# A change to a kernel

A Trainium2 kernel in raw Bass. Each change is traced through the code before it is run; then its result is given, and at the end why.

## The inputs

From the reference program:

~~~python
D_MODEL = 1024
BATCH = 1
SEQ = 512
DEPTH = 2
DEC_BATCH = 8
DEC_SEQ = 1
PAST_LEN = 2048
PAGE_SIZE = 128
N_MIXERS = 2
N_NSA_LAYERS = (DEPTH + 1) // 2
N_GLA_LAYERS = DEPTH // 2
NSA_HEADS = 16
NSA_HEAD_DIM = D_MODEL // NSA_HEADS
NSA_KV_HEADS = 4
NSA_GROUP = NSA_HEADS // NSA_KV_HEADS
NSA_Q_COLS = NSA_HEADS * NSA_HEAD_DIM
NSA_KV_COLS = 2 * NSA_KV_HEADS * NSA_HEAD_DIM
NSA_GATE_OFF = NSA_Q_COLS + 3 * NSA_KV_COLS
NSA_PROJ = NSA_GATE_OFF + 3 * NSA_HEADS
CMP_BLK = 64
SEL_BLK = 64
N_SEL = 16
WINDOW = 512
WIN_Q_BLK = 128
SEL_Q_BLK = 32
ATTN_SCALE = NSA_HEAD_DIM ** -0.5
ROPE_THETA = 10000.0
NEG_INF = -1e30
SEL_FORCE = 1e4
GLA_HEADS = 4
GLA_DK = D_MODEL // 2
GLA_DV = D_MODEL
GLA_DK_HEAD = GLA_DK // GLA_HEADS
GLA_DV_HEAD = GLA_DV // GLA_HEADS
GLA_RANK = 16
GLA_TAU = 16.0
GLA_CHUNK = 32
GLA_SCALE = GLA_DK_HEAD ** -0.5
GLA_PROJ = 2 * GLA_DK + 2 * GLA_DV + GLA_RANK
D_FF = -(-8 * D_MODEL // (3 * 256)) * 256
DN_ALPHA = (2.0 * DEPTH) ** 0.25
~~~

The reference program's inputs, by name, type and shape:

~~~text
x_prompt: float32 [1, 512, 1024]
x_sample: float32 [8, 1, 1024]
cache_cmp_kv: float32 [1, 160, 128, 2, 4, 64]
cache_slc_kv: float32 [1, 160, 128, 2, 4, 64]
cache_win_kv: float32 [1, 8, 512, 2, 4, 64]
state_gla: float32 [1, 8, 4, 128, 256]
page_table: int32 [8, 16]
nsa_w_in: float32 [1, 1024, 2608]
nsa_b_gate: float32 [1, 48]
nsa_pe_cmp: float32 [1, 64, 2, 64]
nsa_w_cmp1: float32 [1, 64, 2, 64, 64]
nsa_w_cmp2: float32 [1, 2, 64, 64]
nsa_w_out: float32 [1, 1024, 1024]
gla_w_in: float32 [1, 1024, 3088]
gla_w_gate2: float32 [1, 16, 512]
gla_b_gate2: float32 [1, 512]
gla_norm_g: float32 [1, 1024]
gla_w_out: float32 [1, 1024, 1024]
ffn_w_gu: float32 [2, 1024, 5632]
ffn_w_down: float32 [2, 2816, 1024]
ln_g: float32 [2, 2, 1024]
ln_b: float32 [2, 2, 1024]
~~~

## The kernel

This version passes the check below. Parts that the changes do not touch are left out, as marked.

~~~python
from collections import namedtuple
from contextlib import ExitStack
import numpy as np
import concourse.bass as bass
from concourse import mybir
ALU = mybir.AluOpType
ACT = mybir.ActivationFunctionType
AX = mybir.AxisListType
F32 = mybir.dt.float32
F32R = mybir.dt.float32r
I32 = mybir.dt.int32
BF16 = mybir.dt.bfloat16
U32 = mybir.dt.uint32
P = 128
D_MODEL = 1024
KT = D_MODEL // P
SEQ = 512
TILES = SEQ // P
NB = 8
NTOK = SEQ + NB
# ... lines 21 to 24 left out
PAGES = PAST // PAGE
N_POOL = 160
HEADS = 16
G = 4
R = 4
D = 64
BLK = 64
WIN = 512
# ... lines 33 to 42 left out
GH = 4
CH = 32
# ... lines 45 to 59 left out
class Semaphores:
    def __init__(self, nc):
        self.nc, self.all = nc, []
    def new(self, name):
        self.all.append(self.nc.alloc_semaphore(name))
# ... lines 65 to 77 left out
def phase_project(nc, io, ps, xT, X, S, cst):
    RAWS, SLOTS = RAW, 3
# ... lines 80 to 89 left out
    with ExitStack() as ctx:
        def sb(name, shape, dt=F32):
            return ctx.enter_context(nc.sbuf_tensor(name, shape, dt))
        def sem(name):
            return cst["sems"].new(name)
        raw = cst["raw"]
        high, low = sb("pw_high", [P, SLOTS, KT, P], F32R), sb("pw_low", [P, SLOTS, KT, P], F32R)
# ... lines 97 to 108 left out
        w_in = [sem("pw_in%d" % s) for s in range(RAWS)]
# ... lines 110 to 149 left out
        def _(sp):
# ... lines 151 to 153 left out
            for u in range(NU):
                if u >= RAWS:
                    sp.wait_ge(low_done, u - RAWS + 1)
                if u < QT:
                    j, r = u // R, u % R
                    for a in range(2):
                        sp.dma_start(raw[:, u % RAWS, :, 64 * a:64 * a + 64], Wq[:, :, j, a, r, :])\
                            .then_inc(w_in[u % RAWS], 16)
                else:
                    sp.dma_start(raw[:, u % RAWS], W[:, :, column(u):column(u) + P]).then_inc(w_in[u % RAWS], 16)
# ... lines 164 to 172 left out
            sp.dma_start(raw[:, NU % RAWS, :, 0:48], W[:, :, 2560:2608]).then_inc(w_in[NU % RAWS], 16)
# ... lines 174 to 189 left out
        def _(pool):
# ... lines 191 to 194 left out
            def take_low(u):
                pool.wait_ge(high_done, u + 1)
                nc.gpsimd.tensor_tensor(low[:, u % SLOTS], raw[:, u % RAWS], high[:, u % SLOTS].bitcast(F32),
                                        ALU.subtract).then_inc(low_done, 1)
            def x_low(n):
# ... lines 200 to 202 left out
                nc.gpsimd.tensor_tensor(X[1][part], xT[part], X[0][part].bitcast(F32), ALU.subtract).then_inc(xl_done, 1)
# ... lines 204 to 223 left out
        def _(pe):
# ... lines 225 to 279 left out
            pe.wait_ge(w_in[NU % RAWS], arrived(NU))
# ... lines 281 to 288 left out
        def _(act):
            def round_high(u):
                if u >= SLOTS:
                    act.wait_ge(proj_done, u - SLOTS + 1)
                act.wait_ge(w_in[u % RAWS], arrived(u))
                nc.scalar.copy(high[:, u % SLOTS], raw[:, u % RAWS]).then_inc(high_done, 1)
# ... lines 295 to 298 left out
            for n in range(2 * NT):
# ... lines 300 to 304 left out
                nc.scalar.copy(X[0][part], xT[part]).then_inc(xh_done, 1)
            for u in range(1, SLOTS):
                round_high(u)
            for u in range(NU):
# ... lines 309 to 316 left out
                nc.scalar.copy(halves(target(u)), ps[:, 2 * (u % 2):2 * (u % 2) + 2, 0:HALF]).then_inc(raw_done, 1)
# ... lines 318 to 329 left out
        def _(dve):
# ... lines 331 to 363 left out
            for a in range(2):
                own = slice(64 * a, 64 * a + 64)
# ... lines 366 to 376 left out
def phase_compress(nc, io, ps, S, cst):
# ... lines 378 to 382 left out
    NALL = NB * PAGES * G + XC
# ... lines 384 to 391 left out
    with ExitStack() as ctx:
        def sb(name, shape, dt=F32):
            return ctx.enter_context(nc.sbuf_tensor(name, shape, dt))
# ... lines 395 to 402 left out
        MAXC = COLS + XC
        other, pre, sig = (nc.alloc_sbuf_tensor_at("c_" + n, [P, 2, MAXC], F32,
                                                   offset=cst["raw_at"] + 8 * NALL + 8 * MAXC * i)
                           for i, n in enumerate(("other", "pre", "sig")))
        rows_sp, rows_act, rows_sw = ([sem("rows_%s%d" % (n, s)) for s in range(2)] for n in ("sp", "act", "sw"))
# ... lines 408 to 462 left out
        def _(act):
# ... lines 464 to 467 left out
            for n, (c, p) in enumerate(UN):
                own = slice(64 * c, 64 * c + 64)
                k = COLS + extra(n)
                if n == len(UN) - 1:
                    act.wait_ge(cst["cmp_out"], 16 * 4)
                    for g in range(G):
                        act.wait_ge(sT_done, g // 2 + 1)
                        nc.scalar.copy(sT[:, g], ps[:, 4 + g, :]).then_inc(sT_ready, 1)
# ... lines 476 to 482 left out
                nc.scalar.activation(sig[own, :, 0:k], pre[own, :, 0:k], ACT.Sigmoid).then_inc(sig_done, 1)
                read_ahead(act, n + 3, 1)
        @block.vector
        def _(dve):
# ... lines 487 to 501 left out
            def prompt_softmax():
# ... lines 503 to 511 left out
                nc.vector.tensor_tensor(sp_[:], sp_[:], mx[:].unsqueeze(2).to_broadcast([P, NP4, NPB]),
                                        ALU.subtract).then_inc(e_ready, 1)
# ... lines 514 to 524 left out
            for n, (c, p) in enumerate(UN):
# ... lines 526 to 529 left out
                own, far = slice(64 * c, 64 * c + 64), slice(64 - 64 * c, 128 - 64 * c)
# ... lines 531 to 540 left out
                if p == 0:
                    nc.vector.tensor_copy(other[own, 0, COLS:COLS + 1], bank[far, 0, COLS:COLS + 1]).then_inc(bias_done, 1)
# ... lines 543 to 545 left out
                nc.vector.tensor_copy(other[own, :, 0:k], bank[far, :, 0:k]).then_inc(other_done, 1)
# ... lines 547 to 550 left out
                nc.vector.scalar_tensor_tensor(out=pre[own, :, 0:k], in0=bank[own, :, 0:k], scalar=pe_bias[own],
                                               in1=other[own, :, 0:k], op0=ALU.add, op1=ALU.add).then_inc(pre_done, 1)
# ... lines 553 to 556 left out
                nc.vector.tensor_tensor(hid[own, :, p * COLS:(p + 1) * COLS], pre[own, :, 0:COLS],
                                        sig[own, :, 0:COLS], ALU.mult).then_inc(hid_done, 1)
# ... lines 559 to 626 left out
    kind, q, s = step
# ... lines 628 to 631 left out
        at = [(q * QB + b) * PAGES + s * SUBP + m for b in batches for m in range(SUBP)]
# ... lines 633 to 652 left out
def phase_cmp_attention(nc, io, ps, S, cst):
    NPB = SEQ // BLK
    COLS = NB * PAGES * G
    with ExitStack() as ctx:
        def sb(name, shape, dt=F32):
            return ctx.enter_context(nc.sbuf_tensor(name, shape, dt))
# ... lines 659 to 731 left out
        def _(act):
            act.wait_ge(pT_done, 1)
            nc.scalar.copy(pT[:], ps[:, 3, :].rearrange("p (t q) -> p t q", t=TILES))
            nc.scalar.copy(vn[:], ps[:, 7, :].rearrange("p (c q) -> p c q", c=4)).then_inc(pT_ready, 1)
# ... lines 736 to 776 left out
def phase_attention(nc, io, ps, X, S, cst, next_units):
# ... lines 778 to 793 left out
    def width(n):
        return (UN[n][1] + 1) * P
# ... lines 796 to 823 left out
    ORDER = []
# ... lines 825 to 835 left out
    dealt, ORDER, held, pair_open = ORDER, [], [], False
# ... lines 837 to 857 left out
    for at, x in enumerate(ORDER):
# ... lines 859 to 861 left out
        kind, n, f = step
# ... lines 863 to 867 left out
    with ExitStack() as ctx:
        def sb(name, shape, dt=F32):
            return ctx.enter_context(nc.sbuf_tensor(name, shape, dt))
# ... lines 871 to 893 left out
        at = S["qT_at"] + NPG * P * 4
# ... lines 895 to 910 left out
        def own(a):
# ... lines 912 to 1122 left out
        def _(act):
# ... lines 1124 to 1133 left out
            def out_high(n):
                p, t, _ = UN[n]
                act.wait_ge(o_done, n // 2 + 1)
                nc.scalar.copy(X[0][:, p, t * P:(t + 1) * P], o_raw[:, n // 2 % 2]).then_inc(o_high, 1)
# ... lines 1138 to 1155 left out
        def _(dve):
# ... lines 1157 to 1164 left out
            def gate(n):
# ... lines 1166 to 1252 left out
            for step in ORDER:
# ... lines 1254 to 1258 left out
                if kind == "qk" and 2 <= n < U + 2:
                    gate(n - 2)
# ... lines 1261 to 1271 left out
                    take_out(n)
Unit = namedtuple("Unit", "W col k0 kc src what m first last dst")
Final = namedtuple("Final", "y gain shift sums mean var std")
FOLD = 256
# ... lines 1276 to 1282 stand in the diff
def gate_up_units(W, h0, nh):
    return [Unit(W, (h0 + m + up * FT) * P, 0, KT, "x", ("gate", "up")[up], m, True, True, None)
            for m in range(nh) for up in range(2)]
def down_units(W, h0, nh):
    return [Unit(W, m * P, h0, nh, "h", "res", m, h0 == 0, h0 + nh == FT, None) for m in range(KT)]
class Walk:
    def __init__(self, stages, bounds):
        self.units, self.passes, self.norms, self.first = [], [], [], []
        for s, (units, head, tail) in enumerate(stages):
            at = len(self.units)
            self.units += units
            self.first.append(at)
            n = len(units)
            self.passes += [(at + i, hf) for hf in range(2) for i in range(head)]
            self.passes += [(at + i, hf) for i in range(head, n - tail) for hf in range(2)]
            for hf in range(2):
                self.passes += [(at + i, hf) for i in range(n - tail, n)]
                if s in bounds:
                    self.norms.append((bounds[s], hf, len(self.passes) - 1))
        self.n = len(self.passes)
        self.end = {p: i for i, p in enumerate(self.passes)}
        kinds = [self.units[u].what for u, _ in self.passes]
        self.kind = kinds
# ... lines 1306 to 1318 left out
def folded_product(nc, bank, high, low, parts, k, n, at=None):
    at = k if at is None else at
    nc.tensor.matmul(bank[:, 0:2 * FOLD].rearrange("p (a n) -> p a n", a=2), high, parts[2][:, :, at, 0:FOLD],
                     start=(k == 0), stop=False)
    return nc.tensor.matmul(bank[:, FOLD:2 * FOLD], low, parts[0][:, at, 0:FOLD], start=False, stop=(k == n - 1))
def paired(t):
    return isinstance(t.W, tuple)
def load_unit(sp, raw, w_in, u, t):
    if paired(t):
        for a in range(2):
            for j in range(2):
                sp.dma_start(raw[64 * a:64 * a + 64, u % RAW, R * j:R * j + R],
                             t.W[a][:, j, :, t.col:t.col + P]).then_inc(w_in[u % RAW], 16)
    else:
        sp.dma_start(raw[:, u % RAW, 0:t.kc], t.W[:, t.k0:t.k0 + t.kc, t.col:t.col + P]).then_inc(w_in[u % RAW], 16)
def phase_trunk(nc, io, ps, cst, name, xT, X, H, stages, bounds, store, early=0, cast=0, begun=0, moved=None, then=None):
    walk = Walk(stages, bounds)
    units, passes, norms = walk.units, walk.passes, walk.norms
    NU, NPASS, NNORM = len(units), walk.n, len(norms)
    if store is not None:
        NNORM -= 2
        before_last, first_half = norms[NNORM - 1][2], norms[NNORM][2]
        norms = norms[:NNORM]
# ... lines 1342 to 1354 stand in the diff
        sg, h = sb("silu", [P, 4, NTOK - FOLD]), sb("h", [P, 4, NTOK - FOLD])
        whole = sb("whole", [P, 2, FOLD])
        high_done, low_done, mm_done = sem("w_high"), sem("w_low"), sem("mm")
        silu_done, out_done, hh_done, hl_done = sem("silu"), sem("out"), sem("h_high"), sem("h_low")
        dve_own, gate_sum = sem("dve_own"), sem("gate_sum")
# ... lines 1360 to 1363 left out
            sem(n) for n in ("ytr", "y_sum", "y_mean", "y_sq", "y_std", "y_rstd", "y_part", "y_done", "y_tabs", "y_out"))
        block = ctx.enter_context(nc.Block())
        def arrived(u):
# ... lines 1367 to 1376 stand in the diff
            else:
                eng.wait_ge(low_done, u + 1 - cast)
        def last_in(s):
            return max(u for u in range(NU) if (u + TURN) % RING == s)
        def width(hf):
            return SPLIT[hf][1] - SPLIT[hf][0]
# ... lines 1383 to 1385 left out
            return [n for n in walk.norm_at(i, after) if n < NNORM]
        def y_bank(t, f):
            return (6, 6, 6, 0, 2)[t] + f
# ... lines 1389 to 1397 stand in the diff
            if i < begun:
                eng.wait_ge(cst["pre_mm"], i + 1)
            else:
                eng.wait_ge(mm_done, i + 1 - begun)
# ... lines 1402 to 1410 left out
        def _(sp):
# ... lines 1412 to 1414 left out
            for u, t in enumerate(units):
                if u < early:
                    continue
                if u >= RAW:
                    split(sp, u - RAW)
                load_unit(sp, raw, w_in, u, t)
# ... lines 1421 to 1438 left out
        def _(pool):
            def take_low(u):
                k = units[u].kc
                pool.wait_ge(high_done, u + 1 - cast)
                nc.gpsimd.tensor_tensor(low(u)[:, 0:k], raw[:, u % RAW, 0:k], high(u)[:, 0:k].bitcast(F32),
                                        ALU.subtract).then_inc(low_done, 1)
            for i in range(-1, NPASS):
                for n in norm_at(i, 5):
                    c = cols(norms[n][1])
                    for k in range(KT):
                        pool.wait_ge(xh_done, n * KT + k + 1)
                        nc.gpsimd.tensor_tensor(X[1][:, k, c], xT[:, k, c], X[0][:, k, c].bitcast(F32),
                                                ALU.subtract).then_inc(xl_done, 1)
# ... lines 1452 to 1454 left out
            if then is not None:
                for u in range(AHEAD):
                    pool.wait_ge(cst["pre_high"][then[0]], u + 1)
                    nc.gpsimd.tensor_tensor(cst["w_low"][:, u], raw[:, u], cst["w_high"][:, u].bitcast(F32),
                                            ALU.subtract).then_inc(cst["pre_low"][then[0]], 1)
        @block.tensor
        def _(pe):
# ... lines 1462 to 1495 left out
            for i, (u, hf) in enumerate(passes):
# ... lines 1497 to 1504 left out
                if i < begun:
                    continue
                if hf == 0 or (u, 0) in passes[0:begun]:
                    split(pe, u)
                if i >= STAT:
                    j = i - STAT
                    if walk.kind[j] == "gate":
# ... lines 1512 to 1515 left out
                for k in range(t.kc):
                    at = t.k0 + k if t.src == "x" else k
                    if t.src == "h" and t.m == 0:
                        pe.wait_ge(hl_done, walk.hidden_at(u, k, hf))
                    if i in fresh:
# ... lines 1521 to 1527 stand in the diff
                    ins = nc.tensor.matmul(psum(i), low(u)[:, k, :], a[0][:, at, c], start=False, stop=(k == t.kc - 1))
                ins.then_inc(mm_done, 1)
            for n, (_, _, e) in enumerate(norms):
# ... lines 1531 to 1538 left out
        def _(act):
            def round_high(u):
                k = units[u].kc
                if u >= RING:
                    made(act, walk.end[(u - RING, 1)])
                act.wait_ge(w_in[u % RAW], arrived(u))
                nc.scalar.copy(high(u)[:, 0:k], raw[:, u % RAW, 0:k]).then_inc(high_done, 1)
            def silu(i):
                g, w = walk.gates[i], width(passes[i][1])
                if passes[i][1] == 0:
# ... lines 1549 to 1555 left out
            def hidden_high(i):
# ... lines 1557 to 1559 left out
                nc.scalar.copy(H[0][:, units[u].m, cols(hf)], h[:, j % 4, 0:width(hf)]).then_inc(hh_done, 1)
# ... lines 1561 to 1581 left out
            for i in range(-1, NPASS):
# ... lines 1583 to 1599 left out
                for n in norm_at(i, 4):
                    w, c = width(norms[n][1]), cols(norms[n][1])
# ... lines 1602 to 1604 left out
                    nc.scalar.activation(sd[:, 0:w], ps[:, STAT + 1, 0:w], ACT.Sqrt, bias=cst["eps"][:])\
                        .then_inc(std_done, 1)
                    for k in range(KT + 1):
                        if k < KT:
                            shift_of(n, k)
                        if k:
                            act.wait_ge(normed, n * KT + k)
                            nc.scalar.copy(X[0][:, k - 1, c], xT[:, k - 1, c]).then_inc(xh_done, 1)
            if then is not None:
                for u in range(AHEAD):
                    made(act, walk.end[(last_in(u), 1)])
                    act.wait_ge(cst["w_in"][then[0]][u], 16)
                    nc.scalar.copy(cst["w_high"][:, u], raw[:, u]).then_inc(cst["pre_high"][then[0]], 1)
            if store is not None:
                turned(2)
                turned(3)
                deviation(2)
                turned(4)
                deviation(3)
# ... lines 1624 to 1635 stand in the diff
                nc.vector.tensor_scalar(store.mean[r, t:t + 1], store.sums[r, t, 0:1], store.sums[r, t, 1:2],
                                        -1.0 / D_MODEL, ALU.add, ALU.mult).then_inc(y_mean, 1)
            def normed_by_token(t):
# ... lines 1639 to 1651 left out
            for i, (u, hf) in enumerate(passes):
                t, w, c = units[u], width(hf), cols(hf)
                if t.what == "gate" and hf == 0:
# ... lines 1655 to 1659 left out
                elif t.what == "up":
# ... lines 1661 to 1674 left out
                    nc.vector.tensor_tensor(H[1][:, t.m, c], h[:, j % 4, 0:w], H[0][:, t.m, c].bitcast(F32),
                                            ALU.subtract).then_inc(hl_done, 1)
# ... lines 1677 to 1705 left out
                for n in norm_at(i, 1):
                    w, c = width(norms[n][1]), cols(norms[n][1])
                    dve.wait_ge(mean_done, n + 1)
                    for q in range(2):
                        x = xT[:, 4 * q:4 * q + 4, c]
                        nc.vector.tensor_tensor(x, x, wide(ps[:, STAT, 0:w], 4), ALU.subtract).then_inc(centred, 1)
# ... lines 1712 to 1737 left out
def phase_gla(nc, io, ps, xT, X, T, cst, r_units, next_units):
    NT = len(ROWS)
    NCH = SEQ // CH
    CPT = P // CH
    SS, EARLY, LOW0, LM = 6, 3, 3072, 32
    SLOTS = CPT + 1
    NR = len(r_units)
    KV = [(t, hp) for t in range(TILES) for hp in range(2)]
# ... lines 1746 to 1748 left out
    ORDER = [("low", 0), ("pass", 0), ("zs", 0)]
# ... lines 1750 to 1754 left out
    for b in range(NB):
# ... lines 1756 to 1761 left out
        if b in (0, 1, 3, 4, 6):
            ORDER.append(("pass", 8 + (0, 1, 3, 4, 6).index(b)))
        if b:
            ORDER.append(("so", b - 1))
    ORDER += [("pass", 13), ("so", NB - 1), ("sfin", 0), ("att", 0), ("att", 1)]
    for t in range(TILES):
        ORDER.append(("kv", 2 * t))
        if t:
            ORDER += [("rec", t - 1), ("norm", t - 1)]
        else:
# ... lines 1772 to 1778 stand in the diff
            ORDER += [("pass", 15), ("silu", 0)]
        if 1 <= t < TILES - 1:
            ORDER.append(("att", t + 1))
        ORDER += [("o", t), ("sq", t)]
# ... lines 1783 to 1789 stand in the diff
    for step in ORDER:
        if step == ("kv", 2):
            banks = (0, 1, 6, 7)
        FILL[step] = n
        for f in range(fills(step)):
            at = banks[n % len(banks)]
            BANK.append((at, used.get(at, 0)))
            used[at] = used.get(at, 0) + 1
            n += 1
    with ExitStack() as ctx:
        def sb(name, shape, dt=F32):
# ... lines 1801 to 1810 stand in the diff
        st = nc.alloc_sbuf_tensor_at("g_state", [P, SLOTS, GH, 256], F32, offset=ep_at)
        lowT = nc.alloc_sbuf_tensor_at("g_lowT", [P, NTOK], F32, offset=ep_at)
        wg = nc.alloc_sbuf_tensor_at("g_w_gate2", [P, 512], F32, offset=ep_at + 2080)
        wl = cst["w_low_rank"]
        ends = sb("ends", [P, GH, NCH])
        ki = lb
        ks = a[:].rearrange("p h n -> p (h n)")[:, 0:GH * SEQ].rearrange("p (h n) -> p h n", h=GH)
        ksn = z[:].rearrange("p h n -> p (h n)")[:, 0:GH * SEQ].rearrange("p (t h n) -> p t h n", t=TILES, h=GH)
        att_at = nc.sbuf_base
        att = sb("att", [P, 2, GH, P])
        HI, LO = slice(0, NB), slice(32, 32 + NB)
        vs = nc.alloc_sbuf_tensor_at("g_vs", [32 + NB, D_MODEL], F32R, offset=att_at)
        pick = nc.alloc_sbuf_tensor_at("g_pick", [32 + NB, NB, P], F32R, offset=ep_at + 4 * 2 * GH * SEQ)
        mask, reset = sb("mask", [P, P], I32), sb("reset", [P, SEQ])
        sst_at = nc.sbuf_base
        early = sb("s_state", [P, EARLY, GH, 256])
        late = nc.alloc_sbuf_tensor_at("g_s_late", [P, SS - EARLY, GH, 256], F32, offset=T["o_at"] + 4096)
        sst = [early[:, i] for i in range(EARLY)] + [late[:, i] for i in range(SS - EARLY)]
        on = nc.alloc_sbuf_tensor_at("g_on", [P, 2, GH, 256], F32, offset=sst_at)
        osn = sb("osn", [P, 256])
        ssq, rs = sb("ssq", [P, NT, GH]), sb("rs", [P, NT, GH])
        raw, w_in = cst["raw"], cst["w_in"]["g"]
        high, low = cst["w_high"], cst["w_low"]
# ... lines 1834 to 1837 left out
        high_done, low_done, mm_done, r_act, r_dve = (sem(n) for n in ("high", "low", "mm", "r_act", "r_dve"))
        fill_done, fill_out = sem("fill"), {i: sem("fill_out%d" % i) for i in (0, 1, 6, 7)}
        soft, logsig, lb_ready, ep_done, ends_done, d_ready, as_done, q_ready, en_done, k_ready, ed_done, ks_ready = (
            sem(n) for n in ("soft", "logsig", "lb", "ep_done", "ends", "d", "as_done", "q_scaled", "en", "k_scaled", "ed",
                             "ks_scaled"))
        spread, decayed, s_done, so_done, so_out = (sem(n) for n in ("spread", "decayed", "s_done", "so", "so_out"))
        kv_done, st_done, att_zero = sem("kv"), sem("st"), sem("att_zero")
        pick_ready, vs_done, vs_split, qd_zero, qd_ready, vs_zero = (sem(n) for n in ("pick", "vs_done", "vs_split", "qd_zero", "qd", "vs_zero"))
        squared, std, rstd, silu, xh_done, xl_done, s_squared, s_std, s_rstd, sxh_done = (
            sem(n) for n in ("squared", "std", "rstd", "silu", "xh", "xl", "s_squared", "s_std", "s_rstd", "sxh"))
        ach, vch = sem("achain"), sem("vchain")
        block = ctx.enter_context(nc.Block())
        q, k = T["qk"][:, 0:GH, 0:SEQ], T["qk"][:, GH:2 * GH, 0:SEQ]
# ... lines 1851 to 1856 stand in the diff
            at, n = BANK[FILL[step] + f]
            eng.wait_ge(fill_out[at], n + 1)
        def evicted(eng, i):
# ... lines 1860 to 1863 left out
        def split(eng, u):
            if u < AHEAD:
                eng.wait_ge(cst["pre_low"]["g"], u + 1)
            else:
                eng.wait_ge(low_done, u + 1 - AHEAD)
        def filled(eng, step, f=0):
            eng.wait_ge(fill_done, FILL[step] + f + 1)
        def left(ins, step, f=0):
            ins.then_inc(fill_out[bank(step, f)], 1)
        def width(i):
            lo, hi = G_SPLIT[PASSES[i][1]]
            return hi - lo
        def cols(t):
            return slice(t * P, t * P + ROWS[t])
        def arrived(u):
            return 16 * (u // RAW + 1)
        @block.sync
        def _(sp):
# ... lines 1882 to 1886 left out
            for u in range(RAW, RAW + AHEAD):
                split(sp, u - RAW)
                load_unit(sp, raw, w_in, u, r_units[u])
# ... lines 1890 to 1893 left out
            for u in range(RAW + AHEAD, NR):
                split(sp, u - RAW)
                load_unit(sp, raw, w_in, u, r_units[u])
            filled(sp, ("vt", 1 + 2 * TILES))
# ... lines 1898 to 1903 left out
                    sp.wait_ge(s_out[b % SS], 16 * (b // SS + 1))
                    sp.wait_ge(so_done, b + 1)
                    state_in(b + SS)
# ... lines 1907 to 1912 stand in the diff
                sp.wait_ge(s_out[s], 16 * len(range(s, NB, SS)))
            sp.wait_ge(p_out, 16)
        @block.gpsimd
        def _(pool):
            def take_low(u):
                pool.wait_ge(high_done, u + 1 - AHEAD)
                nc.gpsimd.tensor_tensor(low[:, u % AHEAD], raw[:, u % RAW], high[:, u % AHEAD].bitcast(F32),
                                        ALU.subtract).then_inc(low_done, 1)
            nc.gpsimd.memset(wg[:], 0.0).then_inc(wg_zero, 1)
            nc.gpsimd.memset(vs[0:LO.start].bitcast(F32), 0.0).then_inc(vs_zero, 1)
            for step in ORDER:
                kind, n = step
                if kind == "sfin":
                    pool.wait_ge(spread, 2 * NB)
                    nc.gpsimd.memset(att[:], 0.0).then_inc(att_zero, 1)
                if kind == "pass" and n % 2 == 1 and n // 2 + AHEAD < NR:
                    take_low(n // 2 + AHEAD)
                if kind == "qd":
                    filled(pool, ("vt", 1 + 2 * TILES))
                    nc.gpsimd.memset(qd[:], 0.0).then_inc(qd_zero, 1)
                if kind in ("gate", "sgate"):
                    at = cols(n) if kind == "gate" else slice(SEQ, NTOK)
                    pool.wait_ge(*((xh_done, n + 1) if kind == "gate" else (sxh_done, 1)))
                    nc.gpsimd.tensor_tensor(X[1][:, :, at], o[:, :, at], X[0][:, :, at].bitcast(F32),
# ... lines 1937 to 1945 stand in the diff
                at, n = BANK[FILL[step] + f]
                if n:
                    pe.wait_ge(fill_out[at], n)
# ... lines 1949 to 1951 left out
            def project(i):
# ... lines 1953 to 1957 left out
                out = ps[:, i % 2, 0:width(i)]
                for kk in range(KT):
                    nc.tensor.matmul(out, high[:, u % AHEAD, kk, :], X[0][:, kk, c], start=(kk == 0), stop=False)
                    nc.tensor.matmul(out, high[:, u % AHEAD, kk, :], X[1][:, kk, c], start=False, stop=False)
                    ins = nc.tensor.matmul(out, low[:, u % AHEAD, kk, :], X[0][:, kk, c], start=False, stop=(kk == KT - 1))
                ins.then_inc(mm_done, 1)
            def low_rank():
                pe.wait_ge(cst["tabs_in"], 16)
                for f, c in enumerate((slice(0, SEQ), slice(SEQ, NTOK))):
                    at = fill(("low", 0), f)
                    for kk in range(KT):
# ... lines 1969 to 2023 left out
            def update(u):
# ... lines 2025 to 2031 left out
                for c in range(CPT):
# ... lines 2033 to 2040 left out
                    ins.then_inc(kv_done, 1)
            def output(t):
                taken(pe, ("att", t))
                pe.wait_ge(st_done, 8 * (2 * t + 2))
                for hp in range(2):
                    at = fill(("o", t), hp)
                    for s in range(2):
# ... lines 2048 to 2050 left out
                        for c in range(CPT):
                            j = t * CPT + c
# ... lines 2053 to 2057 left out
            def turn_out(t):
                for f in range(2):
                    taken(pe, ("o", t), f)
                    at = fill(("oT", t), f)
# ... lines 2062 to 2070 left out
                ins.then_inc(fill_done, 1)
            def next_pass(u):
                pe.wait_ge(cst["pre_low"]["t1"], u + 1)
                pe.wait_ge(xh_done, 2)
# ... lines 2075 to 2081 stand in the diff
                    project(n)
                elif kind == "next":
                    next_pass(n)
                elif kind == "low":
# ... lines 2086 to 2098 left out
                elif kind == "att":
# ... lines 2100 to 2114 left out
        def _(act):
            ch = Chain(act, ach)
            def round_high(u):
                act.wait_ge(mm_done, 2 * (u - AHEAD) + 2)
                act.wait_ge(w_in[u % RAW], arrived(u))
                nc.scalar.copy(high[:, u % AHEAD], raw[:, u % RAW]).then_inc(high_done, 1)
            for step in ORDER:
                kind, n = step
                if kind == "pass":
                    u, hf = PASSES[n]
                    if n not in BY_DVE:
                        act.wait_ge(mm_done, n + 1)
                        nc.scalar.copy(r[:, u, slice(*G_SPLIT[hf])], ps[:, n % 2, 0:width(n)]).then_inc(r_act, 1)
# ... lines 2128 to 2140 left out
                elif kind == "as":
                    act.wait_ge(logsig, 1)
                    nc.scalar.activation(as_[:], z[:, :, SEQ:NTOK], ACT.Exp, scale=1.0 / GLA_TAU).then_inc(as_done, 1)
                elif kind == "decay":
                    act.wait_ge(lb_ready, 1)
                    nc.scalar.activation(ep[:], lb[:], ACT.Exp, scale=1.0 / GLA_TAU).then_inc(ep_done, 1)
                elif kind == "scale_q":
                    act.wait_ge(d_ready, 1)
                    act.wait_ge(ep_done, 1)
                    nc.scalar.activation(ki[:], lb[:], ACT.Exp, scale=-1.0 / GLA_TAU).then_inc(en_done, 1)
# ... lines 2151 to 2168 left out
                elif kind == "sq":
# ... lines 2170 to 2174 left out
                    for hp in range(2):
                        filled(act, ("o", n), hp)
# ... lines 2177 to 2182 left out
                elif kind == "norm":
# ... lines 2184 to 2193 left out
                elif kind == "gate":
                    taken(act, ("oT", n), 0)
                    taken(act, ("oT", n), 1)
                    act.wait_ge(mm_done, len(PASSES))
# ... lines 2198 to 2205 stand in the diff
                    nc.scalar.copy(X[0][:, :, SEQ:NTOK], o[:, :, SEQ:NTOK]).then_inc(sxh_done, 1)
                elif kind == "vs":
                    for c in range(2):
                        taken(act, ("vt", c))
                    act.wait_ge(vs_zero, 1)
                    nc.scalar.copy(vs[HI], v[0:NB, NT - 1, :]).then_inc(vs_done, 1)
        @block.vector
        def _(dve):
            ch = Chain(dve, vch)
            def states(u):
                t, hp = KV[u]
                for c in range(CPT):
                    j = t * CPT + c
                    dve.wait_ge(kv_done, CPT * u + c + 1)
                    if t and hp == 0 and c == 0:
                        filled(dve, ("o", t - 1), 1)
# ... lines 2222 to 2232 left out
            for step in ORDER:
# ... lines 2234 to 2251 left out
                elif kind == "pass" and n in BY_DVE:
                    u, hf = PASSES[n]
                    dve.wait_ge(mm_done, n + 1)
                    nc.vector.tensor_copy(r[:, u, slice(*G_SPLIT[hf])], ps[:, n % 2, 0:width(n)]).then_inc(r_dve, 1)
                elif kind == "logsig":
                    dve.wait_ge(soft, 1)
                    nc.vector.scalar_tensor_tensor(out=z[:], in0=z[:], scalar=0.0, in1=a[:], op0=ALU.min,
                                                   op1=ALU.subtract).then_inc(logsig, 1)
# ... lines 2260 to 2267 left out
                elif kind == "decay":
# ... lines 2269 to 2271 left out
                    nc.vector.tensor_tensor(d4, l4[:, :, :, CH - 1:CH].to_broadcast([P, GH, NCH, CH]), l4,
                                            ALU.subtract).then_inc(d_ready, 1)
# ... lines 2274 to 2294 left out
                elif kind == "qd":
                    dve.wait_ge(qd_zero, 1)
                    diag = qd[:].rearrange("p h b x -> p h (b x)")[:, :, 0:NB * 33 - 32:33]
                    nc.vector.tensor_scalar(diag, T["qk"][:, 0:GH, SEQ:NTOK], GSCALE, None, ALU.mult).then_inc(qd_ready, 1)
# ... lines 2299 to 2335 left out
                elif kind == "gate":
                    dve.wait_ge(silu, 1)
                    for f in range(2):
                        filled(dve, ("oT", n), f)
                        for x in range(4):
                            kk = 4 * f + x
# ... lines 2342 to 2346 left out
def shape_tables():
# ... lines 2348 to 2359 left out
    own = (q // HEADS == k // (PAGES * G)) & ((q % HEADS) // R == k % G)
# ... lines 2361 to 2384 left out
def build(nc, io):
    with ExitStack() as top:
        def sb(name, shape, dt=F32):
            return top.enter_context(nc.sbuf_tensor(name, shape, dt))
        ps = top.enter_context(nc.psum_tensor("ps", [P, 8, 512], F32))
        cst = {"ident": sb("ident", [P, P]), "in": top.enter_context(nc.semaphore("consts_in")), "n": 16,
               "window_out": top.enter_context(nc.semaphore("window_out"))}
        cst["ps"] = ps
        for part in ("sp", "sw"):
            cst["pages_" + part] = [top.enter_context(nc.semaphore("pages_%s%d" % (part, i))) for i in range(DEPTH)]
# ... lines 2395 to 2407 left out
        with nc.Block() as block, nc.sbuf_tensor("vec_rows", [VECS, P], F32) as rows, \
                nc.semaphore("vec_in") as vec_in, nc.semaphore("vec_tr") as vec_tr:
# ... lines 2410 to 2428 left out
        cst["raw"] = sb("w_raw", [P, RAW, KT, P])
        cst["raw_at"] = nc.sbuf_base - RAW * KT * P * 4
        cst["w_in"] = {n: [top.enter_context(nc.semaphore("w_in%d_%s" % (i, n))) for i in range(RAW)] for n in ("t0", "g", "t1")}
        cst["pre_high"], cst["pre_low"] = ({n: top.enter_context(nc.semaphore("pre_%s_%s" % (part, n))) for n in ("g", "t1")}
# ... lines 2433 to 2438 left out
        X = [x_parts[:, part] for part in range(2)] + [x_parts]
# ... lines 2440 to 2488 left out
        cst["w_high"], cst["w_low"] = (sb("w_%s_ahead" % n, [P, AHEAD, KT, P], F32R) for n in ("high", "low"))
        cst["w_low_rank"] = nc.alloc_sbuf_tensor_at("w_low_rank", [P, KT, 32], F32, offset=T["o_at"] - NTOK * 4)
        h_parts = nc.alloc_sbuf_tensor_at("hid_parts", [P, 2, KT, NTOK], F32R, offset=wide_at)
        H = [h_parts[:, part] for part in range(2)] + [h_parts]
        y_early = nc.alloc_sbuf_tensor_at("y_early", [P, 2, D_MODEL], F32, offset=T["o_at"])
        y_late = nc.alloc_sbuf_tensor_at("y_late", [P, len(ROWS) - 2, D_MODEL], F32, offset=wide_at)
        final = Final([y_early[:, t] for t in range(2)] + [y_late[:, t] for t in range(len(ROWS) - 2)],
                      *(nc.alloc_sbuf_tensor_at("y_" + n, [P, D_MODEL], F32, offset=T["o_at"] + at)
# ... lines 2497 to 2501 left out
        stages = [(out_units, 0, KT)] + feed_forward_stages(io, 0) + \
            [(linear_units(Wg[:, :, 0:1024], KT, "x", "copy", T["qk"]), KT, 0),
             (linear_units(Wg[:, :, 1024:2048], KT, "x", "copy", T["o"]), 0, 0)]
        r_units = linear_units(Wg[:, :, 2048:3072], KT, "x", "copy", T["r"])
        kept = [tuple(io[n][0, b].rearrange("t a g d -> (t a g d)")[at * G * D * 2:(at + WIN - 1) * G * D * 2]
                      for n, at in (("new_win_s", 0), ("cache_win", 1))) for b in range(NB)]
        phase_trunk(nc, io, ps, cst, "t0", xT, X, H, stages, {0: 0, 6: 1}, None, early=RAW, moved=(cst["window_out"], kept),
                    then=("g", r_units, [(cst["w_low_rank"][:], Wg[:, :, 3056:3088])]))
        sems.recycle()
        out_units = linear_units(columns(io["gla_w_out"][0]), KT, "x", "res")
# ... lines 2512 to 2518 stand in the diff
         ("new_cmp_s", (1, NB, 1, 2, G, D)), ("new_slc_s", (1, NB, 1, 2, G, D)), ("new_win_s", (1, NB, WIN, 2, G, D)),
         ("new_gla_s", (1, NB, GH, 128, 256))]
_RENAME = {"cache_cmp_kv": "cache_cmp", "cache_slc_kv": "cache_slc", "cache_win_kv": "cache_win"}
# ... lines 2522 to 2526 left out
    data = {_RENAME.get(k, k): np.ascontiguousarray(v) for k, v in inputs.items()}
# ... lines 2528 to 2536 left out
~~~

## The check

Each version is built for the chip and then run in the instruction-level simulator with its race detector on. The run must end, and the outputs must be finite and agree with the reference within bounds. A version can fail by a data race, a semaphore race, a deadlock, NaN or inf, wrong values, a read of memory that it has not written, or a refusal by the build. The simulator fills memory that was never written with NaN and refuses most reads of bytes that still belong to an earlier tile. The race detector takes semaphore waits and drains, with what follows from them, as order. Queue order serves between TensorE's matmuls and transposes, except in the row-tile case below; on another engine it does not order a compute instruction's write after an earlier compute instruction's read, whatever the distance. It also counts as data races, when nothing orders them, two engines on one PSUM bank and 32-partition quadrant, reads included; two matmuls from different row tiles of one tiling mode into one bank and quadrant; and two Pool instructions in which different Q7 cores both read or both write the same 16 partitions, the cores being counted from each operand's start partition. A wait on an engine's compute instruction covers its earlier compute instructions. Most reads of SBUF or PSUM bytes last written under another tensor's name are refused, padding included.

## Change 1, to the kernel above

~~~diff
--- before.py
+++ after.py
@@ -1276,7 +1276,8 @@
 SPLIT = ((0, FOLD), (FOLD, NTOK))
 G_SPLIT = ((0, 256), (256, NTOK))
 LAST_ROWS = tuple((t * P, t * P + n) for t, n in enumerate(ROWS))
-RAW, RING, AHEAD, BEGUN = 4, 8, 2, 2
+RAW, RING, AHEAD, BEGUN, LOADED = 4, 8, 2, 4, 6
+BANK0 = 2
 STAT = 6
 def linear_units(W, n, src, what, dst=None):
     return [Unit(W, m * P, 0, KT, src, what, m, True, True, dst) for m in range(n)]
@@ -1342,13 +1343,15 @@
     TURN = -NU % RING if then is not None else 0
     hidden_read = max(i for i, (u, _) in enumerate(passes) if units[u].src == "h")
     src = {"x": X, "h": H}
+    bank0 = BANK0 if begun else 0
     with ExitStack() as ctx:
         def sb(n, shape, dt=F32):
             return ctx.enter_context(nc.sbuf_tensor(n + "_" + name, shape, dt))
         def sem(n):
             return cst["sems"].new(n + "_" + name)
         raw, w_in = cst["raw"], cst["w_in"][name]
-        own_high, own_low = sb("w_high", [P, RING - AHEAD, KT, P], F32R), sb("w_low", [P, RING - AHEAD, KT, P], F32R)
+        own = sb("w_own", [P, RING - AHEAD, 2, KT, P], F32R)
+        kept = cst["w_next"] if begun else own
         sq = sb("ln_sq", [P, KT, NTOK - FOLD])
         total = sb("ln_sum", [P, 2, NTOK - FOLD])
         sd = sb("ln_sd", [P, NTOK - FOLD])
@@ -1367,10 +1370,10 @@
             return sum(64 if paired(units[v]) else 16 for v in range(u % RAW, u + 1, RAW))
         def high(u):
             s = (u + TURN) % RING
-            return cst["w_high"][:, s] if s < AHEAD else own_high[:, s - AHEAD]
+            return cst["w_high"][:, s] if s < AHEAD else (kept if s < BEGUN else own)[:, s - AHEAD, 0]
         def low(u):
             s = (u + TURN) % RING
-            return cst["w_low"][:, s] if s < AHEAD else own_low[:, s - AHEAD]
+            return cst["w_low"][:, s] if s < AHEAD else (kept if s < BEGUN else own)[:, s - AHEAD, 1]
         def split(eng, u):
             if u < cast:
                 eng.wait_ge(cst["pre_low"][name], u + 1)
@@ -1389,9 +1392,9 @@
         def rows_of(t):
             return LAST_ROWS[t][1] - LAST_ROWS[t][0]
         def psum(i):
-            return ps[:, (i + begun) % STAT, 0:width(passes[i][1])]
+            return ps[:, (i + bank0) % STAT, 0:width(passes[i][1])]
         def both_parts(i):
-            return ps[:, (i + begun) % STAT, 0:2 * FOLD].rearrange("p (a n) -> p n a", a=2)
+            return ps[:, (i + bank0) % STAT, 0:2 * FOLD].rearrange("p (a n) -> p n a", a=2)
         def gates_folded(i):
             return sum(walk.kind[j] == "gate" and passes[j][1] == 0 for j in range(i + 1))
         def made(eng, i):
@@ -1521,7 +1524,7 @@
                         pe.wait_ge(xl_done, fresh[i] * KT + k + 1)
                     a = src[t.src]
                     if hf == 0:
-                        ins = folded_product(nc, ps[:, (i + begun) % STAT], high(u)[:, k, :], low(u)[:, k, :], a, k, t.kc, at)
+                        ins = folded_product(nc, ps[:, (i + bank0) % STAT], high(u)[:, k, :], low(u)[:, k, :], a, k, t.kc, at)
                         continue
                     nc.tensor.matmul(psum(i), high(u)[:, k, :], a[0][:, at, c], start=(k == 0), stop=False)
                     nc.tensor.matmul(psum(i), high(u)[:, k, :], a[1][:, at, c], start=False, stop=False)
@@ -1624,12 +1627,12 @@
                 deviation(4)
         @block.vector
         def _(dve):
-            own = 0
+            steps = 0
             def after(ins):
-                nonlocal own
-                own += 1
+                nonlocal steps
+                steps += 1
                 ins.then_inc(dve_own, 1)
-                dve.wait_ge(dve_own, own)
+                dve.wait_ge(dve_own, steps)
             def mean_by_token(t):
                 r = slice(0, rows_of(t))
                 dve.wait_ge(y_sum, 2 * t + 2)
@@ -1772,7 +1775,7 @@
             ORDER.append(("pass", 14))
         ORDER.append(("kv", 2 * t + 1))
         if t == TILES - 1:
-            ORDER.append(("next", 0))
+            ORDER += [("next", 0), ("ahead", 0)]
         if t:
             ORDER += [("oT", t - 1), ("gate", t - 1)]
         else:
@@ -1783,7 +1786,8 @@
         if t == 1:
             ORDER += [("sT", 0), ("sgate", 0)]
     ORDER.append(("next", 1))
-    ORDER += [("rec", TILES - 1), ("norm", TILES - 1), ("oT", TILES - 1), ("gate", TILES - 1)]
+    ORDER += [("rec", TILES - 1), ("norm", TILES - 1), ("oT", TILES - 1), ("next", 2), ("next", 3),
+              ("gate", TILES - 1)]
     def fills(step):
         return {"low": 2, "zs": 1, "z": 1, "vt": 1, "kt": 1, "att": 1, "o": 2, "oT": 2, "sT": 1}.get(step[0], 0)
     FILL, BANK, n, banks, used = {}, [], 0, (6, 7), {}
@@ -1801,10 +1805,12 @@
             return ctx.enter_context(nc.sbuf_tensor("g_" + name, shape, dt))
         def sem(name):
             return cst["sems"].new("g_" + name)
+        own_at = -(-nc.sbuf_base // 32) * 32
+        z = sb("z", [P, GH, NTOK])
+        lb = sb("lb", [P, GH, SEQ])
+        own = cst["w_next"] = nc.alloc_sbuf_tensor_at("w_next", [P, BEGUN - AHEAD, 2, KT, P], F32R, offset=own_at)
         v = sb("v", [P, NT, D_MODEL])
-        z = sb("z", [P, GH, NTOK])
         as_ = sb("as", [P, GH, NB])
-        lb = sb("lb", [P, GH, SEQ])
         ep_at = nc.sbuf_base
         ep, a = sb("ep", [P, GH, SEQ]), sb("a", [P, GH, NTOK])
         sb("state_tail", [P, 992])
@@ -1851,6 +1857,15 @@
         vT, o, r = T["o"], T["o"], T["r"]
         qd = nc.alloc_sbuf_tensor_at("g_qd", [P, GH, NB, 32], F32, offset=T["o_at"])
         SPREAD, SO = 2, 5
+        def next_parts(u):
+            return (cst["w_high"][:, u], cst["w_low"][:, u]) if u < AHEAD else (own[:, u - AHEAD, 0], own[:, u - AHEAD, 1])
+        def next_high(act, u):
+            act.wait_ge(cst["w_in"]["t1"][u], 64 if paired(next_units[u]) else 16)
+            nc.scalar.copy(next_parts(u)[0], raw[:, u]).then_inc(cst["pre_high"]["t1"], 1)
+        def next_low(pool, u):
+            pool.wait_ge(cst["pre_high"]["t1"], u + 1)
+            nc.gpsimd.tensor_tensor(next_parts(u)[1], raw[:, u], next_parts(u)[0].bitcast(F32),
+                                    ALU.subtract).then_inc(cst["pre_low"]["t1"], 1)
         def bank(step, f=0):
             return BANK[FILL[step] + f][0]
         def taken(eng, step, f=0):
@@ -1907,6 +1922,9 @@
             split(sp, NR - 1)
             for u in range(RAW):
                 load_unit(sp, raw, cst["w_in"]["t1"], u, next_units[u])
+            for u in range(RAW, LOADED):
+                sp.wait_ge(cst["pre_low"]["t1"], u - RAW + 1)
+                load_unit(sp, raw, cst["w_in"]["t1"], u, next_units[u])
             sp.wait_ge(st_done, 2 * GH * NCH // 2)
             sp.dma_start(io["new_gla_p"][0, 0].rearrange("h k v -> k h v"), st[:, (NCH - 1) % SLOTS]).then_inc(p_out, 16)
             for s in range(SS):
@@ -1937,9 +1955,10 @@
                                             ALU.subtract).then_inc(xl_done, 1)
                 if step == ("gate", 0):
                     for u in range(AHEAD):
-                        pool.wait_ge(cst["pre_high"]["t1"], u + 1)
-                        nc.gpsimd.tensor_tensor(cst["w_low"][:, u], raw[:, u], cst["w_high"][:, u].bitcast(F32),
-                                                ALU.subtract).then_inc(cst["pre_low"]["t1"], 1)
+                        next_low(pool, u)
+                if kind == "ahead":
+                    for u in range(AHEAD, BEGUN):
+                        next_low(pool, u)
         @block.tensor
         def _(pe):
             def fill(step, f=0):
@@ -2075,7 +2094,7 @@
                 pe.wait_ge(xl_done, 3)
                 pe.wait_ge(st_done, 8 * (len(KV) - 1) + 2 * (u + 1))
                 for kk in range(KT):
-                    ins = folded_product(nc, ps[:, BEGUN + u], cst["w_high"][:, u, kk, :], cst["w_low"][:, u, kk, :], X, kk, KT)
+                    ins = folded_product(nc, ps[:, BANK0 + u], next_parts(u)[0][:, kk, :], next_parts(u)[1][:, kk, :], X, kk, KT)
                 ins.then_inc(cst["pre_mm"], 1)
             for kind, n in ORDER:
                 if kind == "pass":
@@ -2198,8 +2217,12 @@
                     nc.scalar.copy(X[0][:, :, cols(n)], o[:, :, cols(n)]).then_inc(xh_done, 1)
                     if n == 0:
                         for u in range(AHEAD):
-                            act.wait_ge(cst["w_in"]["t1"][u], 64 if paired(next_units[u]) else 16)
-                            nc.scalar.copy(cst["w_high"][:, u], raw[:, u]).then_inc(cst["pre_high"]["t1"], 1)
+                            next_high(act, u)
+                elif kind == "ahead":
+                    act.wait_ge(kv_done, CPT * len(KV))
+                    filled(act, ("att", TILES - 1))
+                    for u in range(AHEAD, BEGUN):
+                        next_high(act, u)
                 elif kind == "sgate":
                     taken(act, ("sT", 0))
                     act.wait_ge(mm_done, len(PASSES))
@@ -2512,7 +2535,7 @@
         phase_gla(nc, io, ps, xT, X, T, cst, r_units, out_units)
         sems.recycle()
         phase_trunk(nc, io, ps, cst, "t1", xT, X, H, [(out_units, 0, KT)] + feed_forward_stages(io, 1), {0: 2, 6: 3}, final,
-                    early=RAW, cast=AHEAD, begun=BEGUN)
+                    early=LOADED, cast=BEGUN, begun=BEGUN)
 _OUTS = [("y_p", (1, SEQ, D_MODEL)), ("y_s", (NB, 1, D_MODEL)),
          ("new_cmp_p", (1, 1, SEQ, 2, G, D)), ("new_slc_p", (1, 1, SEQ, 2, G, D)), ("new_win_p", (1, 1, WIN, 2, G, D)),
          ("new_gla_p", (1, 1, GH, 128, 256)),
~~~

### Trace

1. The diff, hunk by hunk.
- Constants: BEGUN 2→4, new LOADED=6 and BANK0=2.
- `phase_trunk`: `bank0`; `own_high`/`own_low` merge into `w_own` [P,6,2,KT,P]; `kept` is `cst["w_next"]` or `own`.
- `high`/`low` select by slot; `psum`, `both_parts` and `folded_product` use `bank0`; the DVE counter is renamed `steps`.
- ORDER in GLA gains ("ahead",0), ("next",2) and ("next",3).
- `z` and `lb` move before `v`; `w_next` is laid over them.
- New helpers `next_parts`, `next_high` and `next_low`.
- SP loads units 4 and 5 after `pre_low` waits; Pool and ACT get "ahead" steps; PE writes `ps[:, BANK0 + u]`.
- The t1 call: early=6, cast=4, begun=4.

2. Space under `w_next`. Size is 2·2·8·128·4 = 16384 bytes per partition. `z` is 4·520·4 = 8320 and `lb` 4·512·4 = 8192, together 16512. The last `w_next` byte falls inside `lb`, 128 bytes short of its end, and rounding to 32 adds at most 31. `v` is not touched. The four tensors before `ep_at` have the same sum in either order, and each size is a multiple of 32, so `ep_at` does not move.

3. Does `w_next` survive into t1? After GLA's ExitStack closes, the trunk allocates `w_own` first, at the same base. Its slots 0 and 1 take 2·8192 = 16384 bytes, precisely the `w_next` bytes. Slots s=2,3 go through `kept[:, 0]` and `kept[:, 1]`; s=4..7 through `own[:, 2..5]`, from byte 16384 on. `sq` and later tensors lie past 49152. In t1 TURN is 0, so units 2 and 3 are read under `w_next`, the name that wrote them; units 10 and 11 rewrite them under that name after `made(act, walk.end[(u - RING, 1)])`. In t0 `begun` is 0 and `kept` is `own`. Total size equals the two old tensors.

4. Is `z`/`lb` dead when ACT writes `w_next`? `ksn` is a view of `z`, and `ki` is `lb`. The names and the tail waits indicate that PE reads `ksn` in `update` and `ki` in `att`; those matmul lines are left out. ACT waits `kv_done` ≥ CPT·len(KV) = 4·8 = 32, which is the last increment of update(7). It also waits `filled(act, ("att", 3))`. A wait on a PE instruction covers earlier PE ones. The producers of `ksn` and `ki` precede PE's reads, so their accesses are covered through that chain.

5. ACT's own earlier reads need a chain, since queue order does not order its write after its read. `activation(as_[:], z[:, :, SEQ:NTOK])` reads head 3's tail at bytes 8288..8320, outside `ksn` (8192 bytes) but inside `w_next`. It increments `as_done`; the decoded-state work consumes `as_`, Pool waits `spread` 2·NB before zeroing `att`, and attention follows. The `as_done` wait line is left out; as the decoded-state work needs `as_`, the order likely holds. The `lb` reads feed `ep_done` and `en_done`, used by scaled q and k before att.

6. Can the ACT wait deadlock? "ahead" stands after kv(7) and next(0), in t=3. PE reaches update(7) after needing the banks of update(6). DVE states(6) waits `filled(dve, ("o", 2), 1)`, already earlier on PE. No printed wait of PE before kv(7) asks for an ACT step later than "ahead". PE next(0) waits `xl_done` 3, from gate 0, sgate and gate 1, all in t≤2. Pool's "ahead" waits `pre_high` 3 and 4, from ACT's "ahead" at the same place. The cycle asked about is absent.

7. Loads. SP loads units 0..3, then unit 4 into raw[0] after `pre_low` ≥ 1 and unit 5 into raw[1] after ≥ 2. Pool's `next_low(0)` is the last reader of raw[0], and it follows ACT's read through `pre_high`. The semaphore `w_in["t1"][0]` goes 16, then 32. ACT's wait for 16 came before `pre_low` 1, so the second DMA cannot meet it. The same holds for unit 1. Units 2 and 3 each have their own semaphore at 16. SP's new waits are met at gate(0), which needs none of SP's later stores: the state loads come earlier, and the waits on `st_done` and `s_out` are tail work.

8. The t1 side. SP skips u<6. Unit 6 waits split(sp,2), `pre_low` ≥ 3; unit 7 waits ≥ 4; unit 8 waits `low_done` ≥ 4+1−4 = 1. `arrived(4)` sums v=0,4, giving 32, which matches. `take_low(4)` waits `high_done` ≥ 1. The loops that start rounding are left out; they already had to honour `cast` as a parameter (0 and 2), and nothing printed contradicts 4.

9. Passes. Stage 0 is (out_units, 0, KT), so passes 0..7 are units 0..7 at hf 0; passes 0..3 are the begun ones. GLA writes banks 2,3,4,5. The trunk's `psum(i)` is (i+2)%6: 2,3,4,5,0,1, the same. `made` uses `pre_mm` ≥ i+1 up to 4, then `mm_done` ≥ i+1−4; pass 4 is the first to increment it, so 1 is right. Offset 2 is kept.

10. Are banks 4 and 5 free for next(2) and next(3)? Fills use 6,7 and then 0,1,6,7; projections use 0,1. That leaves the kv products at 2..5. `next_pass` waits `st_done` ≥ 8·7 + 2(u+1): 58, 60, 62, 64. Each chunk gives two counts, so chunk c=u has been evicted, and u=3 waits the full total 64. SO=5 work belongs to the early decode steps, before kv. If chunk c sits in bank 2+c, as the old waits for u=0,1 imply, the bank is clear for each u. Two engines in one bank and quadrant would be an error by the Trainium skill's page on PSUM; here the eviction wait separates them.

11. next(2), next(3) on PE come after oT(3) and wait `pre_low` 3 and 4. Pool gives these at "ahead", before gate(2). They read X columns 0:256 (tiles 0 and 1), covered by `xh_done` 2 and `xl_done` 3. Matmul parts are F32R from ACT's copy and Pool's subtract, as for units 0 and 1. Every operand on Pool is SBUF. The group has `start` at kk=0 in its own bank.

12. Names. `steps` is nonlocal in the DVE function; `own` in the trunk is then only the tensor in printed lines. `FILL[("ahead",0)]` gets no fills. "ahead" is a unique step, and the printed PE chain does not match it.

13. Forecast: a pass. The riskiest new access is ACT's copy into `w_next` over `ksn` and `ki`, closed by `act.wait_ge(kv_done, CPT * len(KV))` with `filled(act, ("att", TILES - 1))`. What remains is a left-out reader of `z` or `lb`, or a left-out use of `begun`/`cast`; a race would be the likelier failure.

Verdict before the run: it passes the check (chance of passing: 83 in 100).

### Result

The version passed the check. It also gave the right result on a Trainium2 chip.

## Why change 1 passed

A near version read memory that it had not written, or went out of bounds:

~~~text
RuntimeError: Attempt to read data for sbuf tensor w_own_t1 (id: 150) accessed memory that's potentially conflicting with
  - g_w_own_21528 (line 1810, 
~~~

From that version to this one:

~~~diff
--- before.py
+++ after.py
@@ -1352,4 +1352,5 @@
         raw, w_in = cst["raw"], cst["w_in"][name]
         own = sb("w_own", [P, RING - AHEAD, 2, KT, P], F32R)
+        kept = cst["w_next"] if begun else own
         sq = sb("ln_sq", [P, KT, NTOK - FOLD])
         total = sb("ln_sum", [P, 2, NTOK - FOLD])
@@ -1370,8 +1371,8 @@
         def high(u):
             s = (u + TURN) % RING
-            return cst["w_high"][:, s] if s < AHEAD else own[:, s - AHEAD, 0]
+            return cst["w_high"][:, s] if s < AHEAD else (kept if s < BEGUN else own)[:, s - AHEAD, 0]
         def low(u):
             s = (u + TURN) % RING
-            return cst["w_low"][:, s] if s < AHEAD else own[:, s - AHEAD, 1]
+            return cst["w_low"][:, s] if s < AHEAD else (kept if s < BEGUN else own)[:, s - AHEAD, 1]
         def split(eng, u):
             if u < cast:
@@ -1808,5 +1809,5 @@
         z = sb("z", [P, GH, NTOK])
         lb = sb("lb", [P, GH, SEQ])
-        own = nc.alloc_sbuf_tensor_at("g_w_own", [P, BEGUN - AHEAD, 2, KT, P], F32R, offset=own_at)
+        own = cst["w_next"] = nc.alloc_sbuf_tensor_at("w_next", [P, BEGUN - AHEAD, 2, KT, P], F32R, offset=own_at)
         v = sb("v", [P, NT, D_MODEL])
         as_ = sb("as", [P, GH, NB])
~~~

The easiest place to break is the handover of units 2 and 3. `phase_gla` splits them into high and low parts before `phase_trunk` allocates `w_own` over the same bytes. `w_next` holds 2·2·8·128·4 = 16384 bytes, and slots 0 and 1 of `w_own` cover as many.

The near version wrote the parts under `g_w_own` but read them in t1 as `own[:, s - AHEAD, ...]`, a view of `w_own_t1`. Its message names both tensors: a read of `w_own_t1` met bytes belonging to `g_w_own`. The task's check states the rule: most reads of SBUF or PSUM bytes last written under another tensor's name are refused.

Here `own = cst["w_next"] = ...` keeps the handle, `kept = cst["w_next"] if begun else own` takes it up, and `(kept if s < BEGUN else own)[:, s - AHEAD, 0]` and its low twin read under the writer's name. Slots 4 to 7 use `own[:, 2]` to `own[:, 5]`, from byte 16384 on, so later writes there leave the kept parts alone.

The earlier contents, `z` and `lb`, are protected at the write by `act.wait_ge(kv_done, CPT * len(KV))`, which is 32, and `filled(act, ("att", TILES - 1))`. No run here removes those waits. The near version addressed the same slots, so its fault is likely one of names only; its chip result is not run.

The trace in hindsight. The forecast was right. Step 3 decided it: it found the overlap with `w_own` and the reads kept under `w_next`, exactly what the near version lacked. Recounted numbers hold: 8320 + 8192 = 16512, 32 for `kv_done`, and 58, 60, 62, 64 for `st_done`.

Step 4 inferred the readers of `ksn` and `ki` from names, step 5 assumed the left-out `as_done` wait, and step 8 left the start of the trunk's rounding open. Step 10 inferred the banks of the kv chunks. The pass shows that the checker found no fault at these places, though it does not prove each inference; the correct chip run shows no harm from them in that run.

To carry over. When one phase prepares data in bytes that the next phase allocates again, check that the next phase reads through the handle that wrote them, and that its new tensor's other slots do not overlap them. Check also that the preparing write waits for the last readers of what lay there.
